# A change to a kernel

A Trainium2 kernel in raw Bass. Each change is traced through the code before it is run; then its result is given, and at the end why.

## The inputs

From the reference program:

~~~python
D_MODEL = 1024
BATCH = 1
SEQ = 256
DEPTH = 2
MEM_LEN = 256
D_RG = 1024
RG_BLOCKS = 4
RG_BLOCK = D_RG // RG_BLOCKS
RG_C = 8.0
CONV_W = 4
D_ML = 1024
ML_HEADS = 4
ML_HEAD_DIM = D_ML // ML_HEADS
ML_CHUNK = 128
D_XA = 1024
XA_HEADS = 4
XA_HEAD_DIM = D_XA // XA_HEADS
N_BRANCH = 3
N_IN = 2 * D_RG + 2 * D_ML + 2 * ML_HEADS + D_XA + N_BRANCH * D_MODEL
D_FF = 3584
N_EXPERTS = 8
TOP_K = 2
MOE_BLOCK = 128
N_DENSE = (DEPTH + 1) // 2
N_MOE = DEPTH // 2
EPS = 1e-6
GRID_W = 64
CTX_LEN = 256
HEAD_DIM = 64
ROPE_BASE = 10000.0
NORM_EPS = 1e-6
NEG_INF = -1e30
Q_BLOCK = 128
DIFF_HEADS = 4
DIFF_WIDTH = DIFF_HEADS * 2 * HEAD_DIM
NA_HEADS = 8
NA_WIDTH = NA_HEADS * HEAD_DIM
NA_MAX_ROWS = 8
NA_COLS = 16
AB_Q_COLS = DIFF_WIDTH + NA_WIDTH
AB_IN = 3 * DIFF_WIDTH + 3 * NA_WIDTH
AB_OUT = DIFF_WIDTH + NA_WIDTH
GQA_HEADS = 16
GQA_KV_HEADS = 4
GQA_GROUP = GQA_HEADS // GQA_KV_HEADS
SWA_WINDOW = 128
C_Q_COLS = GQA_HEADS * HEAD_DIM
C_KV_COLS = GQA_KV_HEADS * HEAD_DIM
def setup_inputs(seed=0):
    out = dict(first_inputs(seed))
    for name, value in second_inputs(seed + 1).items():
        if name != "x":
            out[name + "_2"] = value
    return out
def setup_inputs(seed=0):
    import zlib
    import numpy as np
    out = dict(_drawn_inputs(seed))
    spreads = {}
    factors = {'rg_b_a': 8.0,
     'rg_b_x': 4.862,
     'ml_b_i': 64.0,
     'mem_norm_g': 7.4,
     'norm_g_2': 8.0,
     'diff_lambda_2': 8.0,
     'diff_sub_g_2': 8.0,
     'na_rpb_2': 8.0,
     'attn_sinks_2': 8.0,
     'final_g_2': 32.132}
    for name, (base, spread) in spreads.items():
        noise = np.random.default_rng([zlib.crc32(name.encode()), seed]).standard_normal(out[name].shape)
        drawn = base * np.exp(spread * noise) if base else spread * noise
        out[name] = jnp.asarray(drawn.astype(out[name].dtype))
    for name, factor in factors.items():
        out[name] = (out[name] * factor).astype(out[name].dtype)
    return out
~~~

## The kernel

This version passes the check below. Parts that the changes do not touch are left out, as marked.

~~~python
import itertools
from contextlib import ExitStack
import numpy as np
import concourse.bass as bass
from concourse import mybir
ALU = mybir.AluOpType
ACT = mybir.ActivationFunctionType
F32 = mybir.dt.float32
F32R = mybir.dt.float32r
U32 = mybir.dt.uint32
AX = mybir.AxisListType.X
T = 256
# ... lines 13 to 15 left out
NEG = -1e30
# ... lines 17 to 54 left out
class Engine:
# ... lines 56 to 58 left out
    def done(self, what, *key, by=1):
        what = self.pre + what
        n = self.count[what] = self.count.get(what, 0) + by
        self.ledger.value[(what,) + key] = n
        self.newest = (what,) + key
        return self.ledger.sem(what), by
    def also(self, what, *key):
        self.ledger.value[(self.pre + what,) + key] = self.count[self.pre + what]
    def wait_ge(self, what, *key):
        what = self.pre + what
        if self.counting:
            return
        n = self.ledger.value[(what,) + key]
        if self.seen.get(what, 0) < n:
            self.eng.wait_ge(self.ledger.sem(what), n)
            self.seen[what] = n
    def frees(self, *key):
        self.ledger.handed[(self.pre,) + key] = self.newest
    def freed(self, key):
        if key is None or self.counting:
            return
        by = self.ledger.handed.get((self.pre,) + key)
        if by is not None:
            return self.wait_for(by)
        for what in ("free_a", "free_d"):
            if (self.pre + what,) + key in self.ledger.value:
                return self.wait_ge(what, *key)
        raise KeyError(key)
# ... lines 87 to 126 left out
        self.src, self.kb, self.nc, self.split, self.phase = src, kb, nc, split, phase
        self.n = self.s = self.key = self.slot = self.turn = self.before = self.after = self.h = self.l = self.raw = self.end = None
class Stage:
    def __init__(self, name, form, evac, w, kb, c0, ncols, src, ready=(), norm=None, n0=0, n=T, **more):
        self.name, self.form, self.evac, self.w, self.kb, self.c0, self.ncols = name, form, evac, w, kb, c0, ncols
        self.src, self.ready, self.norm, self.n0, self.n, self.more = src, ready, norm, n0, n, more
    def items(self, t):
        if self.form == "rows":
            return [2 * t, 2 * t + 1]
        if self.form == "tok":
            tbs = self.more["tbs"]
            return [t * len(tbs) + j for j in range(len(tbs))]
        return list(range(8))
class Rotation:
    def __init__(self):
        self.at, self.had, self.place, self.before, self.held = {}, {}, {}, {}, set()
    def take(self, key, choices, hold=False):
        for _ in choices:
            i = choices[self.at.get(choices, 0) % len(choices)]
            self.at[choices] = self.at.get(choices, 0) + 1
            if i not in self.held:
                break
        else:
            raise RuntimeError("all are held")
        self.place[key], self.before[key] = i, self.had.get(i)
        self.had[i] = key
        if hold:
            self.held.add(i)
    def let(self, key):
        self.held.discard(self.place[key])
# ... lines 157 to 163 left out
class Plan:
    def __init__(self, io, mem, v):
        self.io = io
        self.units, self.tiles, self.tile, self.stage = [], [], {}, {}
        self.region, self.phase, self.by_split = [], 0, {}
        self.banks, self.tmp, self.pp, self.pt = Rotation(), Rotation(), Rotation(), Rotation()
# ... lines 170 to 172 left out
        self.bgc, self.ppc, self.ptc, self.tmpc, self.tmpg = BG, TMP4, (0, 1), TMP4, TMP4
        self.ready, self.scored = set(), set()
        self.small = {}
# ... lines 176 to 183 left out
    def put(self, *unit, cost=0.0):
        self.units.append(unit)
        self.clock += cost or COST.get(unit[0], 0.0)
    def add_tile(self, key, src, kb, nc, split=True, slot=None, after=()):
        t = Tile(src, kb, nc, split, self.phase)
        t.n, t.key, t.slot, t.after = len(self.tiles), key, slot, after
# ... lines 190 to 198 left out
    def bank(self, key, choices=None, hold=False):
        choices = choices or FG
        if all(i in self.banks.held for i in choices):
            choices = ALL
        self.banks.take(key, choices, hold)
    def swap(self):
        mine = self.tiles, self.tile, self.banks, self.tmp, self.by_split
        self.tiles, self.tile, self.banks, self.tmp, self.by_split = self.other
        self.other = mine
    def lin(self, g, t, after=None):
# ... lines 209 to 211 left out
        for i in g.items(t):
            self.block(g, t, i, after)
    def begin(self, g, t):
        self.stage[g.name] = g
        tile = self.weight((g.name, t), g.w, g.c0 // 256 + t, g.kb)
        for i in g.items(t):
            tile.end = (g.name, i)
    def block(self, g, t, i, after=None, side=None):
        n = T if side is not None else g.n
# ... lines 221 to 227 stand in the diff
            self.put("lin", g.name, t, i, part, parts, side, cost=cost)
            if part == parts - 1 and side != 0:
                self.soon()
                if side == 1:
                    self.banks.let((g.name, i))
                if g.evac in ("conv_rg", "conv_ml"):
                    self.late += [[1, ("cva", g.name, i)], [2, ("cvd", g.name, i)]]
                if g.evac == "branch" and g.more["br"] == 2:
                    self.late += [[1, ("mga", g.more["l"], i)], [2, ("mgd", g.more["l"], i)]]
                if after is not None:
                    after(i)
# ... lines 239 to 249 left out
    def rest(self, tiles, after=None):
# ... lines 251 to 256 left out
    def until(self, done, fill=False):
        while not all(x in self.ready for x in done):
            if not self.weave() and not (fill and self.fill()):
                self.clock = max(self.clock, min([c.at for c in self.live] or [0.0])) + 0.01
    def gap(self, us, fill=False):
        end = self.clock + us
# ... lines 263 to 274 left out
    def lin_all(self, g, after=None):
# ... lines 276 to 299 left out
    def follow(self, name):
        def after(i):
            self.squares(name, i, i + 1)
            if i:
                self.sums(name, i - 1, i)
            if i == 7:
                self.sums(name, 7, 8)
        return after
    def modulation(self, n, slots=None, after=()):
        for _ in range(min(n, len(self.ada))):
            l, q = self.ada.pop(0)
            for j in range(2):
                t = self.weight(("ada", l, q, j), self.io["ada_w"][l], 2 * q + j, split=False,
                                slot=slots.pop(0) if slots else None, after=after)
                t.end = ("ada", l, q)
            self.put("loads", ("ada", l, q, 1))
            self.asked.append((l, q))
    def modulate(self):
        if not self.asked:
            return False
        l, q = self.asked.pop(0)
        self.bank(("ada", l, q), self.bgc, True)
        self.put("ada", l, q)
        self.unturned.append((l, q))
        return True
    def turn_one(self):
        some = self.copied is not None or bool(self.unturned)
# ... lines 327 to 330 left out
        if self.unturned:
            self.copied = self.unturned.pop(0)
            self.put("adac", *self.copied)
            self.banks.let(("ada",) + self.copied)
        return some
    def fill(self):
        if self.clock < self.fill_at:
            return False
        if self.copied is not None or len(self.unturned) > 1:
            return self.turn_one()
        if len(self.banks.held) > 4:
            return False
        if not self.asked:
            self.modulation(1, [0, 1])
        self.fill_at = self.clock + 6.0
# ... lines 346 to 352 stand in the diff
                while hd > 1 and f"n1.{hd - 2}" not in self.scored:
                    yield 0.5
                t = self.add_tile(("bias", hd), self.io["bias"][hd], 1, 512, split=False, slot=10 + hd % 2,
                                  after=() if hd > 1 else [("ps", "v", f"d0.{i}") for i in range(4)] + [("ps", "v", f"n0.{i}") for i in range(8)])
# ... lines 357 to 384 stand in the diff
                yield 1.5
            self.bank(("v", name), self.bgc)
            self.put("v", name, cost=2 * u)
            self.pt.let(("pt", name))
            yield 1.5
            if sub:
                self.tmp.take(("tmp", name, "sub"), self.tmpc, True)
                self.put("sub0", name)
                yield 1.5
                self.bank(("sub", name), self.bgc, True)
                self.put("sub1", name)
                yield 1.5
# ... lines 397 to 423 left out
    def weave(self):
        while self.side and len(self.live) < self.lanes:
            self.live.append(self.side.pop(0))
        some = False
        for c in list(self.live):
            if c.at > self.clock:
                continue
            some = True
# ... lines 432 to 437 left out
    def drain(self, lanes=2, fill=False, then=None):
        self.soon(True)
        had, ahead = (self.bgc, self.lanes), 0
        self.bgc, self.lanes = ALL, lanes
# ... lines 442 to 446 left out
                self.clock = max(self.clock, min(c.at for c in self.live)) + 0.01
        self.bgc, self.lanes = had
RINGS = (NRAW, NRAW + len(RING2), NRAW)
def place_tiles(tiles, mem, v):
    had, turns, n = {}, {}, 0
    for t in tiles:
        m = t.kb * t.nc
        if t.slot is None:
            t.slot = n % RINGS[t.phase]
            n += 1
        t.turn = turns[t.slot] = turns.get(t.slot, 0) + 1
        t.before = had.get(t.slot)
        if t.phase == 1 and t.slot >= NRAW and (t.before is None or t.before.phase == 0):
            t.after = [("p_hi", "mg1", 7), ("lo", "mg1", 3), ("ps", "br2_1", 7)]
        had[t.slot] = t
        t.raw = v.raws[t.slot][:, 0:m].rearrange("p (k n) -> p k n", n=t.nc)
        if t.split:
            t.h, t.l = (mem[x][:, t.s % NHL, 0:m].rearrange("p (k n) -> p k n", n=t.nc) for x in ("WH", "WL"))
def splits_ahead(units, tiles, tile):
    at, need, newest, by_s = {}, {}, -1, []
    for pos, (kind, *args) in enumerate(units):
        if kind == "lin":
            at[args[0], args[2]] = pos
        elif kind in ("ada", "if", "router", "pair"):
            at[(kind, *args)] = pos
        elif kind == "mga" and args[1] == 7:
            at["pair", f"mg{args[0]}"] = pos
# ... lines 474 to 500 left out
def first_order(p):
    io = p.io
# ... lines 503 to 519 left out
    for l in range(2):
# ... lines 521 to 550 left out
        def rg_chain(l=l):
            for k0 in range(0, 8, 2):
                for step, wait in enumerate((7.0, 5.0, 4.0)):
                    p.put("rgc", l, k0, step)
                    yield wait
# ... lines 556 to 565 left out
        def rows(l=l):
# ... lines 567 to 620 left out
        if l == 0:
# ... lines 622 to 629 left out
            def end():
                p.drain()
                p.apply("mem1")
            swiglu_order(p, "ffn", io["ffn_w1"][0], io["ffn_w3"][0], "ffn_w2_0", 3584, h, (p2, p1), dict(norm="f0"), "addx",
                         hooks={1: lambda: p.put("memload", 1), 3: begin, "end": end}, after=p.follow("x1"))
# ... lines 635 to 666 left out
        while hd not in p.ml_done:
# ... lines 668 to 670 left out
def ml_chain(p, l, hd):
    waits = (3.0, 2.0, 2.0, 1.0, 7.0, 3.0, 5.0)
    for step in range(7):
        if step in (0, 1, 5):
            p.bank(("ml", l, hd, step), p.bgc, step == 1)
        if step == 3:
            p.bank(("ml", l, hd, 3, "n"), p.bgc, True)
            p.bank(("ml", l, hd, 3, "d"), p.bgc, True)
        p.put("ml", l, hd, step, cost=(0.86, 1.72, 0.0, 2.6, 0.0, 0.86, 0.0)[step])
        if step == 2:
            p.banks.let(("ml", l, hd, 1))
        if step == 4:
            p.banks.let(("ml", l, hd, 3, "n"))
# ... lines 684 to 690 stand in the diff
    for i, (g, nfb) in enumerate(groups):
        hid = hids[i % len(hids)]
        if i in hooks:
# ... lines 694 to 700 stand in the diff
            p.lin(s1, t)
            p.lin(s3, t)
            p.turn_one()
        if second:
            p.lin_all(second.pop())
        second.append(Stage(f"{name}c{i}", "rows", evac, p.io[f"{w2}.{i}"], nfb, 0, D, hid, each=s3.name, n=n, **more))
    if "end" in hooks:
        hooks["end"]()
    p.lin_all(second.pop(), after)
def experts_order(p, part):
    io, out = p.io, []
    def put(*u):
        out.append(u + (part,))
# ... lines 714 to 723 left out
        t.end = ("up", part, e, j, which)
# ... lines 725 to 734 left out
        t.end = ("dn", part, e, j)
# ... lines 736 to 781 left out
def second_order(p):
    io = p.io
# ... lines 784 to 829 left out
    p.ppc, p.ptc = tuple(range(10, 16)), (10, 11, 12, 13)
# ... lines 831 to 842 left out
    p.lanes, p.bgc = 5, ALL
# ... lines 844 to 846 left out
    p.lanes, p.bgc = 2, BG
    p.ppc, p.ptc, p.tmpc = (20, 21), (20, 21), (0, 1)
    for i in range(4):
        p.head(f"d1.{i}", 512, members=2, sub=True, kind="diff", part=1, i=i)
    for hd in range(8):
        p.head(f"n1.{hd}", 512, bias=True, kind="near", part=1, hd=hd)
    p.norm("c0.1", src="CTX", tmp="G01", gn=(0, 1, 1), dst="HP", n0=0, of="wab0")
    p.lin_all(Stage("wab0", "rows", "res", io["w_out_ab"], 8, 0, D, "HP", norm="ab0", gate=(0, 0, 1)), p.follow("c0.1"))
    p.put("gains", 0, 1)
    p.gap(2.0)
    p.root("c0.1")
    p.gap(5.0)
    p.apply("c0.1")
    p.gap(3.0)
    p.norm("c1.0", src="CTX", tmp="G5v", gn=(1, 0, 1), dst="HC", of="g0cc2")
    def heads_done():
# ... lines 863 to 869 stand in the diff
    p.root("c1.0")
    wab = Stage("wab1", "rows", "res", io["w_out_ab"], 8, 0, D, "HP", norm="ab1", gate=(0, 0, 0))
    x = p.follow("x0.1")
    p.lin(wab, 0, x)
    p.lin(wab, 1, x)
    p.apply("c1.0")
    p.modulation(2, [12, 13, 14, 15], [("lo", "ab1", 3)])
    p.lin(wab, 2, x)
    p.lin(wab, 3, x)
    p.root("x0.1")
# ... lines 880 to 890 stand in the diff
    ck = Stage("ck", "rows", "f32", w, 8, D, 512, "HP", n=512, dst="G5", **both)
    cv = Stage("cv", "tok", "ctok", w, 8, D + 512, 256, "HP", tbs=(0, 1, 2, 3), **both)
    cq = Stage("cq", "rows", "f32", w, 8, 0, D, "HP", dst="Q8", norm="x1.0")
    first = [(cv, 0), (ck, 0), (ck, 1)]
    p.root("x1.0")
    p.early(first[0:2])
    p.apply("x1.0")
    p.early(first[2:3])
    p.rest(first)
    for blk in range(4):
        p.rope(f"ck{blk}", buf="G5", blk=blk, n0=T, stage="ck")
    p.ppc, p.ptc = tuple(range(30, 39)), (30, 31, 32, 33)
    p.tmpc, p.lanes = TMP4, 4
# ... lines 904 to 920 left out
        t.end = ("wc", j, 7)
# ... lines 922 to 944 left out
    swiglu_order(p, "g1", io["ffn_w1_2"][1], io["ffn_w3_2"][1], "ffn_w2_2_1", 2816, "HP", ("HD0", "HD1"), dict(norm="x1.1"), "res",
                 after=p.follow("final2"), gate=(1, 1, 0))
    p.root("final2")
    p.apply("final2")
def views(mem):
# ... lines 950 to 964 left out
    F, G = mem["F"], mem["G"]
    v.buf = {f"F{i}": F[i] for i in range(8)}
    v.buf.update({f"G{i}": G[i] for i in range(6)})
    v.buf["X"], v.buf["CTX"] = mem["X"], mem["CTX"]
    for i in (4, 5):
        v.buf[f"G{i}v"] = G[i].rearrange("p a n -> p (a n)").rearrange("p (k n) -> p k n", n=T)
    v.buf["Q8"] = G[0].rearrange("p a n -> p (a n)").rearrange("p (k n) -> p k n", n=T)
    v.pair = {n: Pair(*mem["P"][i]) for i, n in enumerate(("h", "p1", "p2"))}
    v.pair["HP"] = Pair(*mem["HP"])
    v.pair["HC"] = Pair(*(x[:, :, T:2 * T] for x in mem["HP"]))
    v.pair["HD0"], v.pair["HD1"] = (Pair(*(x[:, :, i * T:i * T + T] for x in mem["HD"])) for i in range(2))
# ... lines 976 to 981 stand in the diff
    v.V1 = PQ[:, 0:1024].rearrange("p (t n) -> p t n", t=4)
    def pp(i):
        if i < 10:
            return f5[:, i, :]
        if i < 20:
            return PQ[:, 2048 + 256 * (i - 10):2304 + 256 * (i - 10)]
        if i < 30:
            return PQ[:, 512 * (i - 20):512 * (i - 19)]
        return G[1][:, i - 30, :] if i < 34 else PQ[:, 1024 + 512 * (i - 34):1536 + 512 * (i - 34)]
    def pt(i):
# ... lines 992 to 999 left out
    v.pp, v.pt = pp, pt
# ... lines 1001 to 1007 left out
    v.rows = lambda name: P("ml_rows", name)[0:4, :]
    rows = mem["R"][:, 0, :], F[0][:, 5, :], F[0][:, 6, :], mem["R"][:, 1, :], mem["R"][:, 2, :], F[0][:, 7, :]
# ... lines 1010 to 1075 left out
SCALE = {"mem": 1.0 / 16, "diff": 0.125, "near": 0.125, "swa": 0.125}
# ... lines 1077 to 1091 left out
def tensor_program(nc, T_, pe, plan, mem, v):
    PS = mem["PS"]
    ident, ones = v.C("ident"), v.C("one").to_broadcast([128, 128])
    def bank(key):
        pe.freed(plan.banks.before[key])
        return PS[:, plan.banks.place[key], :]
# ... lines 1098 to 1112 left out
    def lin(name, t, i, part, parts, side=None):
        g, w = plan.stage[name], weight((name, t))
        for ready in g.ready:
            pe.wait_ge(*ready)
# ... lines 1117 to 1120 left out
        out, norm = PS[:, plan.banks.place[name, i], :], g.norm
# ... lines 1122 to 1140 left out
        for j, (lh, ll, rh, rl) in enumerate(pairs):
            if norm:
                pe.wait_ge("lo", norm, ks[j] // 2)
            if "each" in g.more:
                pe.wait_ge("hid_lo", g.more["each"], ks[j])
            first, end = j == 0 and part == 0, j == len(pairs) - 1 and part == parts - 1
# ... lines 1147 to 1151 left out
    def kout(name, j, i):
# ... lines 1153 to 1156 left out
        pe.wait_ge("lo", g.norm, j)
# ... lines 1158 to 1167 left out
        tmp = scratch_of(plan, name)
# ... lines 1169 to 1186 left out
    def turned(l, q):
        mrow, out = mem["MROW"], bank(("turn", l, q))
        consts()
        pe.wait_ge("free_a", "ada", l, q)
# ... lines 1191 to 1200 left out
        spec = plan.heads[name]
        head_ready(spec)
        ps = bank(("s", name, qb, m))[:, 0:spec["nk"]]
# ... lines 1204 to 1208 left out
                tile = plan.tile["bias", spec["hd"]]
# ... lines 1210 to 1216 left out
        spec = plan.heads[name]
# ... lines 1218 to 1224 left out
    def vv(name):
        spec = plan.heads[name]
        nkb, out = spec["nk"] // 128, bank(("v", name))
        pt = v.pt(plan.pt.place["pt", name])
        for qb in range(spec["qbs"]):
            pe.wait_ge("free_a", "t", name, qb)
# ... lines 1231 to 1241 left out
        spec = plan.ropes[name]
# ... lines 1243 to 1257 left out
    def acol(l):
        out = bank(("acol", l))
        pe.wait_ge("rows", l, "m")
# ... lines 1261 to 1263 left out
    def ml(l, hd, step):
        W, F = v.ml_rows(hd), mem["F"]
        if step == 0:
            pe.wait_ge("rows", l, "m")
# ... lines 1268 to 1280 left out
        elif step == 3:
            bn, bd = bank(("ml", l, hd, 3, "n")), bank(("ml", l, hd, 3, "d"))
            pe.wait_ge("free_d", "ml", l, hd, 1)
# ... lines 1284 to 1296 left out
    def router():
        w, h, out = weight(("router",)), v.pair["h"], bank(("router",))[0:8, 0:T]
        for k in range(8):
            pe.wait_ge("lo", "f1", k // 2)
# ... lines 1301 to 1321 left out
    def tt(q, tb):
        out = bank(("tt", q, tb))
        pe.wait_ge("nrm", "f1", 3)
# ... lines 1325 to 1327 left out
    def gather(e, step, part):
        if part == 0 and e == 0:
# ... lines 1330 to 1333 left out
            if step > 2:
                pe.wait_ge("free_d", "tt", 2, 1)
# ... lines 1336 to 1346 left out
        src = (v.TTh, v.TTl)[(step - 1) // 2]
# ... lines 1348 to 1354 left out
    def up(e, j, which, part):
        key = ("up", part, e, j, which)
        w = weight(key)
        for i in range(8):
            pe.wait_ge("free_a", "g", part, e - e % 2, i)
        out = bank(key)[:, 0:256]
        product(out, [(v.xg(e, 0, k), v.xg(e, 1, k), w.h[:, k, :], w.l[:, k, :]) for k in range(8)]).then_inc(*pe.done("ps", *key))
    def turn(e, j, part):
        out, tm = bank(("tr", part, e, j)), mem["TMP1"][:, plan.tmp.place["tmp", "moe", part, e, j], :]
        pe.wait_ge("free_d", "up", part, e, j, 1)
# ... lines 1365 to 1368 left out
    def down(e, j, part):
        w, (oh, ol) = weight(("dn", part, e, j)), v.hs(e, j)
        pe.wait_ge("free_d", "tr", part, e, j)
# ... lines 1372 to 1413 left out
        if kind in do:
# ... lines 1415 to 1418 left out
def scalar_program(nc, S, ac, plan, mem, v):
# ... lines 1420 to 1422 left out
    def bank(key):
        return PS[:, plan.banks.place[key], :]
    def tile(key, upto):
        while state["split"] < upto:
            t = plan.by_split[state["split"]]
            state["split"] += 1
            if t.s >= NHL:
                ac.wait_ge("ps", *plan.by_split[t.s - NHL].end)
            ac.wait_ge(f"land{t.slot}", t.turn)
            m = t.kb * t.nc
            S.activation(mem["WH"][:, t.s % NHL, 0:m], v.raws[t.slot][:, 0:m], ACT.Copy).then_inc(*ac.done("w_hi", t.s))
    def tmp(key, n=T):
        return tmp2(mem, plan.tmp.place[key])[:, 0:n] if state["phase"] == 9 else mem["TMP1"][:, plan.tmp.place[key], 0:n]
# ... lines 1436 to 1445 left out
        spec = plan.norms[name]
# ... lines 1447 to 1453 left out
    def napp(name):
        spec = plan.norms[name]
# ... lines 1456 to 1463 left out
        for j in range(4):
            ks = slice(2 * j, 2 * j + 2)
            t = v.blocks(spec["tmp"], 2 * j, 2 * j + 2)
            ac.wait_ge("nrm", name, j)
# ... lines 1468 to 1475 left out
    def lin(name, t, i, part, parts, side=None):
# ... lines 1477 to 1479 left out
        ps, kind = bank((name, i))[:, 0:g.n], g.evac
        if kind == "f32" and i % 2:
            ac.wait_ge("ps", name, i)
            S.activation(buf[g.more["dst"]][:, i, 0:g.n], ps, ACT.Copy).then_inc(*ac.done("free_a", name, i))
        elif kind == "conv_rg":
            l = g.more["l"]
            ac.wait_ge("ps", name, i)
            S.activation(F[3][:, i, :], ps, ACT.Identity, bias=P(f"conv_rg_b{l}", i), scale=P(f"conv_rg_w{l}", 24 + i)).then_inc(
                *ac.done("cv_0", name, i))
        elif kind == "gelu":
            ac.wait_ge("ps", name, i)
            S.activation(F[4][:, i, :], ps, ACT.Gelu_apprx_tanh).then_inc(*ac.done("free_a", name, i))
        elif kind == "tanh_r":
# ... lines 1493 to 1495 left out
            S.activation(F[5][:, i, :], ps, ACT.Tanh, bias=H(f"rg_b_a{l}", i), scale=0.5).then_inc(*ac.done("free_a", name, i))
            ac.wait_ge("lam")
            ac.wait_ge("free_a", name, i)
            s_ = mem["LAMS"][:, 8 * l + i:8 * l + i + 1]
            S.activation(F[0][:, i, :], F[5][:, i, :], ACT.Tanh, bias=s_, scale=s_).then_inc(*ac.done("rg_t", l, i))
        elif kind == "tanh_i":
            l = g.more["l"]
            ac.wait_ge("ps", name, i)
            S.activation(F[6][:, i, :], ps, ACT.Tanh, bias=H(f"rg_b_x{l}", i), scale=0.5).then_inc(*ac.done("free_a", name, i))
        elif kind == "conv_ml":
# ... lines 1506 to 1511 left out
            S.activation(tmp(("tmp", name, i)), ps, ACT.Identity, bias=P(f"conv_ml_b{l}", i), scale=P(f"conv_ml_w{l}", 24 + i)).then_inc(
                *ac.done("cv_0", name, i))
        elif kind == "og":
            ac.wait_ge("ps", name, i)
            ac.wait_ge("rgy", g.more["l"], 7)
            S.activation(F[4][:, i, :], ps, ACT.Tanh, scale=0.5).then_inc(*ac.done("free_a", name, i))
        elif kind == "gate":
            ac.wait_ge("ps", name, i)
            ac.freed(plan.tmp.before["tmp", name, i])
            b = H(f"b_merge{g.more['l']}", g.more["gi"] * 8 + i)
            S.activation(tmp(("tmp", name, i)), ps, ACT.Tanh, bias=b, scale=0.5).then_inc(*ac.done("free_a", name, i))
        elif kind == "silu":
# ... lines 1524 to 1529 stand in the diff
            if g.more["before"]:
                ac.wait_ge("ps", g.more["before"], 7)
            S.activation(hid.h[:, i, 0:g.n], tmp(("tmp", g.more["other"], i), g.n), ACT.Copy).then_inc(*ac.done("hid_hi", name, i))
    def cva(name, i):
        g = plan.stage[name]
        if g.evac == "conv_rg":
            ac.wait_ge("free_d", name, i)
            S.activation(v.pair["p1"].h[:, i, :], F[3][:, i, :], ACT.Copy).then_inc(*ac.done("cv_hi", name, i))
            return
        l, y, c = g.more["l"], tmp(("tmp", name, i)), v.pair["p2"]
# ... lines 1540 to 1543 left out
    def e(name, qb, m):
        spec = plan.heads[name]
        at, nk = plan.small[name, qb, m], spec["nk"]
        st = mem["SM"][:, at:at + 4]
        ps, scale = bank(("s", name, qb, m))[:, 0:nk], SCALE[spec["kind"]]
# ... lines 1549 to 1551 left out
        S.activation(dst, ps, ACT.Exp, bias=st[:, 1:2], scale=scale, accum_out=st[:, 2:3]).then_inc(*ac.done("exp", name, qb, m))
        ac.frees("s", name, qb, m)
        if spec["kind"] == "swa":
            S.activation(st[:, 3:4], P("sinks", spec["hd"]), ACT.Exp, bias=st[:, 1:2]).then_inc(*ac.done("sink", name, qb))
    def t(name, qb):
        spec = plan.heads[name]
# ... lines 1558 to 1561 left out
        S.activation(pt[:, 0:nkb, qb * 128:qb * 128 + 128], bank(("t", name, qb))[:, 0:spec["nk"]].rearrange("p (k n) -> p k n", n=128),
                     ACT.Copy).then_inc(*ac.done("free_a", "t", name, qb))
    def vv(name):
        out, src = result_of(v, plan.heads[name], bank(("v", name)))
        ac.wait_ge("ps", "v", name)
        S.activation(out, src, ACT.Copy).then_inc(*ac.done("free_a", "v", name))
    def sub0(name):
        spec = plan.heads[name]
        ac.wait_ge("free_a", "v", name)
# ... lines 1571 to 1577 left out
    def rgc(l, k0, step):
        if k0 == 0 and step == 0:
            ac.wait_ge("rg_t", l, 7)
            S.activation(F[5][:, :, :], F[0][:, :, :], ACT.Sqrt, scale=-1.0).then_inc(*ac.done("rg_sqrt", l))
    def row(l, step):
# ... lines 1583 to 1585 left out
        elif step == 3:
            ac.wait_ge("rows", l, "m")
            S.activation(v.rw[4], v.rw[4], ACT.Exp, scale=-1.0).then_inc(*ac.done("rows_em", l))
    def ml(l, hd, step):
        W = v.ml_rows(hd)
        if step == 0:
            ac.wait_ge("free_d", "ml", l, hd, 0)
            ac.wait_ge("free_d", "acol", l)
# ... lines 1594 to 1602 left out
    def pair(name):
        what, l = name[:-1], int(name[-1])
        src, dst = PAIRS[what]
        if what == "xa":
            for hd in range(4):
                ac.wait_ge("free_a", "v", f"mem{l}.{hd}")
# ... lines 1609 to 1612 left out
        S.activation(v.pair[dst].h[:, :, :], buf[src][:, :, :], ACT.Copy).then_inc(*ac.done("p_hi", name))
# ... lines 1614 to 1618 left out
    def mga(l, i):
        ac.wait_ge("merged", f"br2_{l}", i)
        ac.wait_ge("ps", f"br1_{l}", 7)
        S.activation(v.pair["p1"].h[:, i, :], F[7][:, i, :], ACT.Copy, scale=0.5).then_inc(*ac.done("p_hi", f"mg{l}", i))
    def h2a(name, i):
        n0 = T if name == "co" else 0
        if name == "co":
            for hd in (2 * i, 2 * i + 1):
                ac.wait_ge("free_a", "v", f"c.{hd}")
            ac.wait_ge("ps", "cv", 3)
            src = buf["Q8"][:, i, :]
        else:
# ... lines 1631 to 1637 left out
            else:
                for hd in (2 * i - 8, 2 * i - 7):
                    ac.wait_ge("free_a", "v", f"n{p}.{hd}")
            src = buf["G0" if i < 4 else "G1"][:, i % 4, p * T:p * T + T]
        S.activation(v.pair["HP"].h[:, i, n0:n0 + T], src, ACT.Copy).then_inc(*ac.done("p_hi", name, i))
    def adac(l, q):
# ... lines 1644 to 1646 left out
        S.activation(mem["MROW"][:, :], bank(("ada", l, q)), ACT.Copy).then_inc(*ac.done("free_a", "ada", l, q))
# ... lines 1648 to 1656 left out
    def gather(e_, step, part):
        for i in (2 * step - 2, 2 * step - 1) if step else ():
# ... lines 1659 to 1665 left out
            last.then_inc(*ac.done("free_a", "g", part, e_, i))
# ... lines 1667 to 1690 left out
        state.update(split=0)
# ... lines 1692 to 1714 left out
        if kind in do:
            do[kind](*args)
def scratch_of(plan, name):
    spec = plan.norms[name]
    return spec["sq"] if "sq" in spec else spec["tmp"]
PAIRS = {"xa": ("F2", "p1"), "yrg": ("F3", "p2")}
def norm_begins(eng, plan, name, k0, k1):
    spec = plan.norms[name]
# ... lines 1723 to 1729 left out
    elif name == "mem1":
        eng.wait_ge("mem", 1)
        eng.wait_ge("lo", "xa0")
    elif name == "x1":
        eng.wait_ge("lo", "f0", 3)
    elif name in ("f0", "f1"):
# ... lines 1736 to 1743 left out
    elif name == "x0.0":
        eng.wait_ge("nrm", "final1", k1 // 2 - 1)
        eng.wait_ge("ps", "norm", "final1", 8)
    elif name == "c0.1":
        eng.wait_ge("lo", "ab0", 3)
    elif name in ("x0.1", "c1.0"):
        for hd in range(8):
            eng.wait_ge("ps", "v", f"n1.{hd}")
def vector_program(nc, V, dv, plan, mem, v):
# ... lines 1753 to 1755 left out
    add, sub, mult, mx, mn, eq = ALU.add, ALU.subtract, ALU.mult, ALU.max, ALU.min, ALU.is_equal
    def bank(key):
        return PS[:, plan.banks.place[key], :]
    def tile(key, upto):
        while state["split"] < upto:
# ... lines 1761 to 1764 left out
            V.tensor_tensor(mem["WL"][:, t.s % NHL, 0:m], v.raws[t.slot][:, 0:m], mem["WH"][:, t.s % NHL, 0:m].bitcast(F32), sub).then_inc(
                *dv.done("w_lo", t.s))
    def tmp(key, n=T):
        return tmp2(mem, plan.tmp.place[key])[:, 0:n] if state["phase"] == 9 else mem["TMP1"][:, plan.tmp.place[key], 0:n]
# ... lines 1769 to 1808 left out
        V.tensor_scalar(m, bank(("norm", name))[:, 0:T], 1.0 / D, EPS, mult, add).then_inc(*dv.done("norm_m", name))
# ... lines 1810 to 1812 left out
    def napp(name):
        spec = plan.norms[name]
        src, y = buf[spec["src"]], R[:, 1, :]
# ... lines 1816 to 1825 left out
        for j in range(5):
            if j < 4:
# ... lines 1828 to 1830 left out
                last.then_inc(*dv.done("nrm", name, j))
# ... lines 1832 to 1836 left out
            if "gn" not in spec:
                V.tensor_tensor(l_[:, ks, :], t, h[:, ks, :].bitcast(F32), sub).then_inc(*dv.done("lo", name, j - 1))
# ... lines 1839 to 1841 left out
            last.then_inc(*dv.done("lo", name, j - 1))
# ... lines 1843 to 1848 left out
    def lin(name, t, i, part, parts, side=None):
        g = plan.stage[name]
        if part == parts - 1 and side != 0:
            ps, kind = bank((name, i))[:, 0:g.n], g.evac
            if kind == "f32" and i % 2 == 0:
                dv.wait_ge("ps", name, i)
                V.tensor_copy(buf[g.more["dst"]][:, i, 0:g.n], ps).then_inc(*dv.done("free_d", name, i))
            elif kind == "vtok":
                dv.wait_ge("ps", name, i)
                V.tensor_copy(F[1][:, (i % 2) * 4 + t, :], ps).then_inc(*dv.done("free_d", name, i))
            elif kind == "vdtok":
                dv.wait_ge("ps", name, i)
                V.tensor_copy(F[0][:, (i % 2) * 4 + i // 2, :], ps).then_inc(*dv.done("free_d", name, i))
            elif kind == "gtok":
                dv.wait_ge("ps", name, i)
                V.tensor_copy(buf[f"G{g.more['dst']}"][:, i % 4, 256 * t:256 * t + 256], ps[:, 0:256]).then_inc(*dv.done("free_d", name, i))
            elif kind == "ctok":
                dv.wait_ge("ps", name, i)
                V.tensor_copy(v.V1[:, i, :], ps[:, 0:256]).then_inc(*dv.done("free_d", name, i))
            elif kind == "conv_rg":
                dv.wait_ge("cv_0", name, i)
                conv(F[3][:, i, :], ps, f"conv_rg_w{g.more['l']}", i).then_inc(*dv.done("free_d", name, i))
            elif kind == "conv_ml":
                dv.wait_ge("cv_0", name, i)
                conv(tmp(("tmp", name, i)), ps, f"conv_ml_w{g.more['l']}", i).then_inc(*dv.done("cv", name, i))
            elif kind == "branch":
                gate, br = g.more["gate"], g.more["br"]
                y = tmp(("tmp", gate, i))
                dv.wait_ge("free_a", gate, i)
                dv.wait_ge("ps", name, i)
                into = F[7][:, i, :] if br == 0 else y
                V.scalar_tensor_tensor(into, y, 1.0, ps, add, mult).then_inc(*dv.done("free_d", name, i))
                if br:
                    dv.wait_ge("free_d", name, i)
                    V.tensor_tensor(F[7][:, i, :], F[7][:, i, :], y, add).then_inc(*dv.done("merged", name, i))
                dv.frees("tmp", gate, i)
# ... lines 1885 to 1895 stand in the diff
            elif kind == "res":
                dv.wait_ge("ps", name, i)
                res(g, i, ps).then_inc(*dv.done("free_d", name, i))
    def res(g, i, ps):
        l, at, s_ = g.more["gate"]
        dv.wait_ge("free_d", "turn", l, 11 if at else 5)
        to = CTX if s_ else X
        return V.scalar_tensor_tensor(to[:, i, :], ps, v.amount(l, at, s_, i), to[:, i, :], mult, add)
    def kout(name, j, i):
        if j == 3 and i % 2:
            dv.wait_ge("ps", name, i)
            for b in (i - 1, i):
                ps = bank((name, i - 1))[:, b % 2 * T:b % 2 * T + T]
                res(plan.stage[name], b, ps).then_inc(*dv.done("free_d", name, b))
# ... lines 1910 to 1921 left out
    def turned(l, q):
        dv.wait_ge("ps", "turn", l, q)
        ps = bank(("turn", l, q))[:, 0:8].rearrange("p (n s) -> p n s", s=2)
        for s_ in range(2):
            last = V.tensor_tensor(mem["MOD"][:, l, s_, 4 * q:4 * q + 4], ps[:, :, s_], P(f"ada_b{l}", 4 * q, 4), add)
        last.then_inc(*dv.done("free_d", "turn", l, q))
    def e(name, qb, m):
        spec = plan.heads[name]
        at, nk, scale = plan.small[name, qb, m], spec["nk"], SCALE[spec["kind"]]
        st, src = mem["SM"][:, at:at + 4], bank(("s", name, qb, m))[:, 0:nk]
        dv.wait_ge("ps", "s", name, qb, m)
        dv.turn(V.reduce_max(st[:, 0:1], src, AX))
        if spec["kind"] == "swa":
            dv.turn(V.tensor_scalar(st[:, 0:1], st[:, 0:1], scale, P("sinks", spec["hd"]), mult, mx))
            scale = 1.0
        V.tensor_scalar(st[:, 1:2], st[:, 0:1], -scale, None, mult).then_inc(*dv.done("neg_max", name, qb, m))
    def n(name, qb, m):
        spec = plan.heads[name]
        at, nk = plan.small[name, qb, m], spec["nk"]
# ... lines 1941 to 1949 left out
        else:
# ... lines 1951 to 1953 left out
            V.scalar_tensor_tensor(probs, tmp(("tmp", name, qb, m), nk), st[:, 1:2], probs, mult, add).then_inc(*dv.done("probs", name, qb))
            dv.frees("tmp", name, qb, m)
    def sub2(name):
        spec = plan.heads[name]
# ... lines 1958 to 1967 left out
    def rope2(name):
# ... lines 1969 to 1971 left out
        V.tensor_tensor(tm, bank(("rope", name))[:, 0:T], v.C2("sin"), mult).then_inc(*dv.done("free_d", "rope", name))
# ... lines 1973 to 1975 left out
    def rgc(l, k0, step):
# ... lines 1977 to 1981 left out
        elif step == 1:
            dv.wait_ge("free_a", f"rgx{l}", 7)
# ... lines 1984 to 1988 left out
        else:
            dv.wait_ge("free_a", f"ay{l}", 7)
# ... lines 1991 to 1993 left out
    def row(l, step):
        rw = v.rw
        if step == 0:
# ... lines 1997 to 2000 left out
            V.tensor_scalar(rw[1], ps[0:4, T:2 * T], v.rows(2 * l + 1), None, add).then_inc(*dv.done("free_d", "if", l))
            dv.wait_ge("free_d", "if", l)
# ... lines 2003 to 2009 left out
        else:
# ... lines 2011 to 2016 left out
            V.tensor_tensor(rw[4], rw[2], rw[3], add).then_inc(*dv.done("rows", l, "m"))
    def acol(l):
        dv.wait_ge("ps", "acol", l)
        V.tensor_copy(mem["ACOL"][:, 0:8], bank(("acol", l))[:, 0:8]).then_inc(*dv.done("free_d", "acol", l))
    def ml(l, hd, step):
        W = v.ml_rows(hd)
        hv = F[5][:, 2 * hd:2 * hd + 2, :]
        if step == 0:
# ... lines 2025 to 2027 left out
            dv.wait_ge("free_d", "acol", l)
# ... lines 2029 to 2032 left out
            V.tensor_copy(W[:, 2, :], ps[:, T:2 * T]).then_inc(*dv.done("free_d", "ml", l, hd, 0))
        elif step == 2:
# ... lines 2035 to 2039 left out
            last.then_inc(*dv.done("free_d", "ml", l, hd, 1))
        elif step == 4:
# ... lines 2042 to 2050 left out
            dv.wait_ge("free_a", f"og{l}", 7)
# ... lines 2052 to 2065 left out
    def pair(name):
        src, dst = PAIRS[name[:-1]]
        h, l_ = v.pair[dst].h[:, :, :].bitcast(F32), v.pair[dst].l[:, :, :]
        dv.wait_ge("p_hi", name)
        V.tensor_tensor(l_, buf[src][:, :, :], h, sub).then_inc(*dv.done("lo", name))
    def yml(l, hd):
        k, c = slice(2 * hd, 2 * hd + 2), v.pair["p2"]
        dv.wait_ge("yml_hi", l, hd)
        V.tensor_tensor(c.l[:, k, :], F[5][:, k, :], c.h[:, k, :].bitcast(F32), sub).then_inc(*dv.done("lo", f"yml{l}", hd))
    def mgd(l, i):
        m = v.pair["p1"]
        dv.wait_ge("p_hi", f"mg{l}", i)
        made = V.scalar_tensor_tensor(m.l[:, i, :], F[7][:, i, :], 0.5, m.h[:, i, :].bitcast(F32), mult, sub)
        if i % 2:
            made.then_inc(*dv.done("lo", f"mg{l}", i // 2))
    def h2d(name, i):
        p, HP, n0 = name[2:] == "1", v.pair["HP"], T if name == "co" else 0
        src = buf["Q8"][:, i, :] if name == "co" else buf["G0" if i < 4 else "G1"][:, i % 4, p * T:p * T + T]
        dv.wait_ge("p_hi", name, i)
        made = V.tensor_tensor(HP.l[:, i, n0:n0 + T], src, HP.h[:, i, n0:n0 + T].bitcast(F32), sub)
        if i % 2:
            made.then_inc(*dv.done("lo", name, i // 2))
# ... lines 2088 to 2092 left out
        rt, ps, idx, gates, mk = mem["RT"], bank(("lg",)), mem["IDX"], mem["GT"], mem["MK"]
# ... lines 2094 to 2114 left out
        ps, fl = bank(("mkT",)), mem["RT"][0:1, 64:66]
# ... lines 2116 to 2122 left out
        ps = bank(("pos",))
# ... lines 2124 to 2130 left out
    def ttl(q, tb):
        c = slice(q * 256, q * 256 + 512)
        dv.wait_ge("tt_hi", q, tb)
        V.tensor_tensor(v.TTl[:, tb, c], bank(("tt", q, tb)), v.TTh[:, tb, c].bitcast(F32), sub).then_inc(*dv.done("free_d", "tt", q, tb))
# ... lines 2135 to 2144 left out
    def gather(e_, step, part):
        for x in (e_, e_ + 1) if step == 0 else ():
# ... lines 2147 to 2152 left out
            V.tensor_copy(v.gate_col(x), bank(("g", part, x, "gc"))[:, 0:1]).then_inc(*dv.done("free_d", "g", part, x, "gc"))
    def up(e_, j, which, part):
        if which:
            key = ("tmp", "moe", part, e_, j)
            y = mem["TMP1"][:, plan.tmp.place[key], :]
            dv.wait_ge("free_d", "g", part, e_, "gc")
            dv.wait_ge("free_a", "up", part, e_, j, 0)
# ... lines 2160 to 2162 left out
    def turn(e_, j, part):
        oh, ol = v.hs(e_, j)
        dv.wait_ge("hs_hi", part, e_, j)
        V.tensor_tensor(ol, bank(("tr", part, e_, j))[:, 0:256], oh.bitcast(F32), sub).then_inc(*dv.done("free_d", "tr", part, e_, j))
# ... lines 2167 to 2171 left out
    def finish(e_, part):
        for q in range(4):
            dv.wait_ge("ps", "fin", part, e_, q)
            V.tensor_tensor(X[:, 2 * q:2 * q + 2, :], X[:, 2 * q:2 * q + 2, :], bank(("fin", part, e_, q)).rearrange("p (k n) -> p k n", k=2),
                            add).then_inc(*dv.done("free_d", "fin", part, e_, q))
# ... lines 2177 to 2181 left out
        state.update(split=0)
# ... lines 2183 to 2204 left out
    def gains(l, i):
        dv.wait_ge("free_d", "turn", l, 9 if i else 3)
# ... lines 2207 to 2219 left out
        if kind in do:
            do[kind](*args)
def sync_program(nc, SP, sp, plan, mem, v):
    io, F = plan.io, mem["F"]
    state = {"sent": 0, "phase": 1}
    def load(t):
# ... lines 2226 to 2230 left out
        else:
            sp.wait_ge("ps", *was.end)
        for thing in t.after:
            sp.wait_ge(*thing)
        SP.dma_start(v.raws[t.slot][:, 0:t.kb * t.nc], t.src).then_inc(*sp.done(f"land{t.slot}", t.turn, by=16))
# ... lines 2236 to 2255 left out
    def iota():
        sp.wait_ge("ps", "br2_1", 7)
# ... lines 2258 to 2282 left out
        if kind in do:
            do[kind](*args)
    sp.wait_ge("nrm", "final2", 3)
# ... lines 2286 to 2291 left out
        mem = {}
# ... lines 2293 to 2322 left out
        mem["HP"] = (sb("HPH", [128, 8, 512], F32R), sb("HPL", [128, 8, 512], F32R))
# ... lines 2324 to 2328 left out
            mem["G"] = [sb(f"G{i}", [128, 4, 512], F32, s3)[:, :, :] for i in range(6)]
            mem["PQ"] = sb("PQ", [128, 3584], F32, s3)
# ... lines 2331 to 2334 left out
        plan = Plan(io, mem, v)
# ... lines 2336 to 2371 left out
    ac = (t % 64).astype(np.float32)[:, None] * inv
# ... lines 2373 to 2377 left out
def lay_out(x):
# ... lines 2379 to 2395 left out
    rows = np.zeros((128, 4), np.float32)
# ... lines 2397 to 2408 left out
    bias = np.full(full.shape, NEG, np.float32)
    bias[:, inside] = full[:, inside]
    bias = bias.reshape(8, 2, 128, T).transpose(0, 2, 1, 3)
# ... lines 2412 to 2442 left out
    io = {n: nc.dram_tensor("in_" + n.replace(".", "_"), a.shape, mybir.dt.from_np(a.dtype), kind="ExternalInput").ap() for n, a in arrays.items()}
# ... lines 2444 to 2447 left out
~~~

## The check

Each version is built for the chip and then run in the instruction-level simulator with its race detector on. The run must end, and the outputs must be finite and agree with the reference within bounds. A version can fail by a data race, a semaphore race, a deadlock, NaN or inf, wrong values, a read of memory that it has not written, or a refusal by the build. The simulator fills memory that was never written with NaN and refuses most reads of bytes that still belong to an earlier tile. The race detector takes semaphore waits and drains, with what follows from them, as order. Queue order serves between TensorE's matmuls and transposes, except in the row-tile case below; on another engine it does not order a compute instruction's write after an earlier compute instruction's read, whatever the distance. It also counts as data races, when nothing orders them, two engines on one PSUM bank and 32-partition quadrant, reads included; two matmuls from different row tiles of one tiling mode into one bank and quadrant; and two Pool instructions in which different Q7 cores both read or both write the same 16 partitions, the cores being counted from each operand's start partition. A wait on an engine's compute instruction covers its earlier compute instructions. Most reads of SBUF or PSUM bytes last written under another tensor's name are refused, padding included.

## Change 1, to the kernel above

~~~diff
--- before.py
+++ after.py
@@ -221,7 +221,7 @@
         parts = (4 if n == 512 else 2) if g.form == "rows" else 1
         if not side:
             self.bank((g.name, i), None, side == 0)
-            if g.evac in ("conv_ml", "silu", "gate"):
+            if g.evac in ("conv_ml", "silu", "silu_tanh", "gate"):
                 self.tmp.take(("tmp", g.name, i), self.tmpg)
         cost = 0.357 * n / 256 * (2 if g.form in ("diag", "dtok") else g.kb) / parts
         for part in range(parts):
@@ -346,7 +346,7 @@
         return self.modulate()
     def head(self, name, nk, qbs=2, members=1, bias=False, sub=False, **spec):
         self.heads[name] = dict(nk=nk, qbs=qbs, members=members, bias=bias, sub=sub, **spec)
-        u = 0.43 * nk / 256
+        u, roomy = 0.43 * nk / 256, spec["kind"] in ("diff", "near") and spec["part"]
         def chain():
             if spec["kind"] == "near" and bias:
                 hd = spec["hd"]
@@ -357,28 +357,32 @@
                 t.end = ("s", name, 1, 0)
                 self.put("loads", ("bias", hd))
             self.pt.take(("pt", name), self.ptc, True)
+            together = range(members) if roomy else None
             for qb in range(qbs):
-                for m in range(members):
-                    while len(self.banks.held) > 6:
-                        yield 0.3
-                    self.bank(("s", name, qb, m), self.bgc, True)
-                    self.put("s", name, qb, m, cost=2 * u if spec["kind"] == "mem" else u + 0.43 * bias)
-                    if qb == qbs - 1 and m == members - 1:
-                        self.scored.add(name)
-                    yield 1.5
-                    if m == 0:
-                        self.pp.take(("pp", name, qb), self.ppc, True)
-                    else:
-                        self.tmp.take(("tmp", name, qb, m), self.tmpc, True)
-                    self.small[name, qb, m] = 4 * (self.n["small"] % 32)
-                    self.n["small"] += 1
-                    self.put("e", name, qb, m)
-                    self.banks.let(("s", name, qb, m))
-                    yield 2.0
-                    self.put("n", name, qb, m)
-                    if m:
-                        self.tmp.let(("tmp", name, qb, m))
-                    yield 1.5
+                for some in [together] if roomy else [[m] for m in range(members)]:
+                    for m in some:
+                        while len(self.banks.held) > 6:
+                            yield 0.3
+                        self.bank(("s", name, qb, m), self.bgc, True)
+                        self.put("s", name, qb, m, cost=2 * u if spec["kind"] == "mem" else u + 0.43 * bias)
+                        if qb == qbs - 1 and m == members - 1:
+                            self.scored.add(name)
+                        yield 0.8 if roomy and m < members - 1 else 1.5
+                    for m in some:
+                        if m == 0:
+                            self.pp.take(("pp", name, qb), self.ppc, True)
+                        else:
+                            self.tmp.take(("tmp", name, qb, m), self.tmpc, True)
+                        self.small[name, qb, m] = 4 * (self.n["small"] % 32)
+                        self.n["small"] += 1
+                        self.put("e", name, qb, m)
+                        self.banks.let(("s", name, qb, m))
+                        yield 1.2 if roomy and m < members - 1 else 2.5 if roomy else 2.0
+                    for m in some:
+                        self.put("n", name, qb, m)
+                        if m:
+                            self.tmp.let(("tmp", name, qb, m))
+                        yield 0.8 if roomy and m < members - 1 else 3.5 if roomy else 1.5
                 self.bank(("t", name, qb), self.bgc)
                 self.put("t", name, qb, cost=u)
                 self.pp.let(("pp", name, qb))
@@ -684,7 +688,7 @@
             p.banks.let(("ml", l, hd, 3, "d"))
         yield waits[step]
     p.ml_done.add(hd)
-def swiglu_order(p, name, w1, w3, w2, f, src, hids, ready, evac, n=T, hooks={}, after=None, **more):
+def swiglu_order(p, name, w1, w3, w2, f, src, hids, ready, evac, n=T, hooks={}, after=None, gate_by="silu", **more):
     fb = f // 128
     groups = [(g, min(8, fb - g)) for g in range(0, fb, 8)]
     second = []
@@ -694,7 +698,7 @@
             hooks[i]()
         if second and second[-1].src == hid:
             p.lin_all(second.pop())
-        s1 = Stage(f"{name}a{i}", "rows", "silu", w1, 8, g * 128, nfb * 128, src, n=n, **ready)
+        s1 = Stage(f"{name}a{i}", "rows", gate_by, w1, 8, g * 128, nfb * 128, src, n=n, **ready)
         s3 = Stage(f"{name}b{i}", "rows", "up", w3, 8, g * 128, nfb * 128, src, n=n, other=s1.name, hid=hid,
                    before=f"{name}c{i - len(hids)}" if i >= len(hids) else None, **ready)
         for t in range(nfb // 2):
@@ -863,7 +867,7 @@
         p.until([f"d1.{i}" for i in range(4)] + [f"n1.{hd}" for hd in range(8)], True)
         p.halves("ab1", range(8), lambda i: [])
     swiglu_order(p, "g0c", io["ffn_w1_2"][0], io["ffn_w3_2"][0], "ffn_w2_2_0", 2816, "HP", ("HC",), dict(norm="c0.1"), "res",
-                 hooks={"end": heads_done}, after=p.follow("c1.0"), gate=(0, 1, 1))
+                 hooks={"end": heads_done}, gate_by="silu_tanh", after=p.follow("c1.0"), gate=(0, 1, 1))
     p.norm("x0.1", src="X", tmp="G4v", gn=(0, 1, 0), dst="HP", n0=0, of="wab1")
     p.until([("ab1", j) for j in range(4)])
     p.put("gains", 1, 0)
@@ -880,11 +884,10 @@
     while p.modulate():
         pass
     p.apply("x0.1")
-    def one_pair():
-        p.modulation(1, [0, 1])
-        p.modulate()
+    p.modulation(1, [16, 17], [("lo", "ab1", 3), ("nrm", "c1.0", 3)])
+    p.modulation(1, [16, 17])
     p.norm("x1.0", src="X", tmp="G4v", gn=(1, 0, 0), dst="HP", n0=0, of="g0xc2")
-    swiglu_order(p, "g0x", io["ffn_w1_2"][0], io["ffn_w3_2"][0], "ffn_w2_2_0", 2816, "HP", ("HD0", "HD1"), dict(norm="x0.1"), "res", hooks={i: one_pair for i in range(3)},
+    swiglu_order(p, "g0x", io["ffn_w1_2"][0], io["ffn_w3_2"][0], "ffn_w2_2_0", 2816, "HP", ("HD0", "HD1"), dict(norm="x0.1"), "res", hooks={i: p.modulate for i in range(3)},
                  after=p.follow("x1.0"), gate=(0, 1, 0))
     w = io["w_in_c"]
     both = dict(norms=("c1.0", "x1.0"), at=(T, 0))
@@ -976,6 +979,7 @@
     v.raws = [mem["RAW"][:, i, :] for i in range(NRAW)]
     v.raws += [F[i][:, :, :].rearrange("p a n -> p (a n)") for i in RING2 + (0, 1)]
     v.raws += [mem["BIAS"][:, :], mem["PQ"][:, 1024:1536]] + [G[i].rearrange("p a n -> p (a n)") for i in range(4)]
+    v.raws += [mem["PQ"][:, 0:2048], G[5].rearrange("p a n -> p (a n)")]
     f5 = F[5][:, :, :].rearrange("p (a b) n -> p a (b n)", b=2)
     f6 = F[6][:, :, :].rearrange("p (s k) n -> p s k n", s=2)
     PQ = mem["PQ"]
@@ -1524,6 +1528,10 @@
             ac.wait_ge("ps", name, i)
             ac.freed(plan.tmp.before["tmp", name, i])
             S.activation(tmp(("tmp", name, i), g.n), ps, ACT.Silu).then_inc(*ac.done("free_a", name, i))
+        elif kind == "silu_tanh":
+            ac.wait_ge("ps", name, i)
+            ac.freed(plan.tmp.before["tmp", name, i])
+            S.activation(tmp(("tmp", name, i), g.n), ps, ACT.Tanh, scale=0.5).then_inc(*ac.done("tanh", name, i))
         elif kind == "up":
             hid = v.pair[g.more["hid"]]
             ac.wait_ge("free_d", name, i)
@@ -1885,11 +1893,19 @@
             elif kind == "addx":
                 dv.wait_ge("ps", name, i)
                 V.tensor_tensor(X[:, i, :], X[:, i, :], ps, add).then_inc(*dv.done("free_d", name, i))
+            elif kind == "silu_tanh":
+                y = tmp(("tmp", name, i), g.n)
+                dv.wait_ge("tanh", name, i)
+                V.scalar_tensor_tensor(y, y, 1.0, ps, add, mult).then_inc(*dv.done("free_d", name, i))
             elif kind == "up":
                 y, hid = tmp(("tmp", g.more["other"], i), g.n), v.pair[g.more["hid"]]
-                dv.wait_ge("free_a", g.more["other"], i)
                 dv.wait_ge("ps", name, i)
-                V.tensor_tensor(y, y, ps, mult).then_inc(*dv.done("free_d", name, i))
+                if plan.stage[g.more["other"]].evac == "silu":
+                    dv.wait_ge("free_a", g.more["other"], i)
+                    V.tensor_tensor(y, y, ps, mult).then_inc(*dv.done("free_d", name, i))
+                else:
+                    dv.wait_ge("free_d", g.more["other"], i)
+                    V.scalar_tensor_tensor(y, y, 0.5, ps, mult, mult).then_inc(*dv.done("free_d", name, i))
                 dv.wait_ge("hid_hi", name, i)
                 V.tensor_tensor(hid.l[:, i, 0:g.n], y, hid.h[:, i, 0:g.n].bitcast(F32), sub).then_inc(*dv.done("hid_lo", name, i))
                 dv.frees("tmp", g.more["other"], i)
~~~

### Trace

1. The hunks in order.
   - `block`: evac `silu_tanh` also takes a TMP slot from `self.tmpg`.
   - `head`: adds `roomy` (kinds diff/near with `part` 1). Score banks `("s", name, qb, m)` of both members are taken first, then both `e`, then both `n`. Touches banks, pp, tmp and SM columns.
   - `swiglu_order`: adds `gate_by`.
   - `g0c` passes `gate_by="silu_tanh"`.
   - `one_pair` hooks go. Two `modulation(1, [16, 17])` calls come before `g0x`, the first with `after` = `("lo","ab1",3)`, `("nrm","c1.0",3)`. The hooks become `p.modulate`.
   - `views`: two more raws, `PQ[:, 0:2048]` and the whole of `G[5]`.
   - ScalarE `lin`: `silu_tanh` writes tanh(ps/2) to TMP and increments `tanh`.
   - VectorE `lin`: `silu_tanh` computes (y+1)*ps and increments `free_d`. `up` branches on the evac of the other stage.

2. Arithmetic of the new gate. y = tanh(x/2), then `scalar_tensor_tensor(y, y, 1.0, ps, add, mult)` gives (y+1)x, then `(y, y, 0.5, ps, mult, mult)` gives 0.5(tanh(x/2)+1)x times the up product. Since 0.5(1+tanh(x/2)) is sigmoid(x), this is silu(x)*up. Each VectorE instruction has one PSUM tensor and one SBUF tensor, which is legal because the Trainium skill's page "PSUM — Partial Sum Buffer" allows one PSUM tensor input. The values are right.

3. Does the bank of a `silu_tanh` block get freed too early? TensorE `freed` looks for `free_a`, then `free_d`, under the key. ScalarE now records `tanh`, not `free_a`, so the lookup falls to `free_d`, which VectorE increments after its own read. VectorE reads only after `dv.wait_ge("tanh", name, i)`, hence after the ScalarE read of that bank, so the two engines do not meet in the bank. Closed by that wait.

4. Can `up` read y before it is final? It waits `dv.wait_ge("free_d", g.more["other"], i)`, a completion wait on the same engine, as the skill asks for a same-engine read after write. ScalarE's Copy into `hid.h` waits `free_d` of the up stage. TMP reuse goes through `ac.freed(plan.tmp.before["tmp", name, i])`, and `dv.frees("tmp", g.more["other"], i)` still follows `hid_lo`. Closed.

5. Head reorder, d1.0, qb 0: s0, s1, e0, e1, n0, n1. The banks of s0 and s1 are both held until their `e`, so neither can be given away. e0 writes a pp slot and e1 a TMP slot, each held past its `n` or `t`. SM columns: `small` is set per member, 4*(n%32), so e0 and e1 use different columns, and each `n` looks up its own entry. A column returns after 32 uses, long after its `n` in the VectorE order. n1 is in place on probs after n0, as before. Its leading waits are in lines 1951 to 1953, left out.

6. Does the tmp pool run out? `tmpc` is `(0, 1)` and `lanes` is 2. Each lane holds at most one tmp at a time: member 1, let at its `n`, then `sub`. Two slots suffice. The score banks held rise from one to two per lane, so at most four for the two lanes. The value of BG is left out. When all of BG is held, `bank` falls back to ALL, and what that picks between two parts of a foreground block cannot be checked. This stays an open risk, not a finding. For n1 heads `members` is 1, and the order is unchanged.

7. Slot numbers. Bias uses `slot=10 + hd % 2`, so raws[10] is BIAS, raws[11] is `PQ[:, 1024:1536]`, and raws[12..15] are G0 to G3. The added entries are therefore 16 = `PQ[:, 0:2048]` and 17 = G5 as 2048 columns. G0 to G3 already take these ada tiles in 2048 columns, so the width fits.

8. Do slot 16 loads meet live data in PQ? pp 20 and 21 are `PQ[:, 0:1024]`, and bias slot 11 is inside 1024:1536. `("lo","ab1",3)` is VectorE's `h2d`, after `p_hi` 7 of ab1. For i=7 that follows ScalarE's `free_a` of `v` n1.6 and n1.7, and other i cover the earlier heads. All scores, bias reads and pp reads precede those. The placement of pt 20 and 21 is left out, but TensorE's read in `vv` precedes `free_a` too. Later, `V1` in columns 0:1024 is written by `ctok`, after cv's products. The g0x hooks issue the ada products before that. Slot 16 closes on `("lo","ab1",3)`.

9. Does `place_tiles` overwrite the new `after`? Only for `t.phase == 1`, whose waits name layer-one stages of the first half. Slots 12 to 15 carry their own `after` in this same part of the plan, which agrees with another phase here. The first tiles of slots 16 and 17 have `before` None, so `after` is their protection. The second call has no `after`, but its tiles wait `sp.wait_ge("ps", *was.end)` on the first pair.

10. Slot 17, G5. Who last used it? `p.norm("c1.0", src="CTX", tmp="G5v", ...)`, with `G5v` a view of G[5]. The load waits `("nrm","c1.0",3)`. What follows that increment? ScalarE `napp`, last trip j=3: `t = v.blocks(spec["tmp"], 6, 8)`, then `ac.wait_ge("nrm", name, j)`, and after it the instructions making the high half from `t`. So nrm 3 starts the ScalarE read of G5v blocks 6 and 7; it does not end it. VectorE's loop has five trips: `nrm` j=3 is incremented on the fourth, and `lo` 3 only on the fifth. The increment therefore says nothing about the last ScalarE reads, and with `gn` the VectorE lines for `lo` are left out.

11. Does anything else order that DMA after ScalarE's read? `("lo","ab1",3)` comes from `heads_done`, planned before `p.apply("c1.0")`, so it is earlier on VectorE. The tile has no `before`. Slots 12 to 15, earlier in SP order, wait only on `("lo","ab1",3)`. Ring tiles ahead of it, such as those of `wab`, wait on VectorE's `w_lo` of a tile an earlier ring turn away. `wab` reads HP with `norm="ab1"`, not HC, so its products do not need `lo` of c1.0. HC is first consumed by `cv` and `ck`, after g0x. No printed wait on SP reaches ScalarE's c1.0 reads of blocks 6 and 7.

12. The write covers all 128 partitions and all 2048 columns of G5, so it includes blocks 6 and 7 (columns 1536 to 2047). A DMA write from the SP queue and a ScalarE read of the same bytes stand unordered. It could pass in time if the issue came late, yet the detector counts semaphore order, not time.

13. Modulation bookkeeping. Two pairs are asked ahead, three hooks call `p.modulate`, and each takes one from `asked`; a hook on an empty list returns False. Before, three pairs were asked in the hooks, now two. `ada` may hold fewer at that point, and the count left is not printed.

14. Ranking. The new gate is sound through `tanh` and `free_d`, and slot 16 is sound through `lo` ab1. The certain fault among the printed lines is the G5 load released by `nrm` of c1.0 instead of something after ScalarE's reads. The fallback to ALL banks is possible only. The forecast is a data race on G5 between the ada weight DMA and ScalarE's reads of c1.0's scratch.

Verdict before the run: it fails with a data race (chance of passing: 19 in 100).

### Result

The version failed with a data race.

~~~text
RaceCondition: Single-core race (core 0)
WRITE(G5) without proper synchronization with prior op READ(G5) which is DVE instruction #2476, but this WRITE is only synchronized with DVE instructions through #2475. The current op is SDMA packets on HWDGE queue of SP (qSPDynamicHW) engines 0,1,2,3,4,5,6,7,8,9,10,11,12,13,14,15 (#618 on engine 0).
Prior Instruction I-48824 : DVE TensorScalarPtr wait:S[s_hi]>=39 out=[dt.float32r@HPL_set+2304:[[4096, 128], [1, 256]]] in=[dt.float32@G5_set+1024:[[2048, 128], [1, 256]], dt.float32@MOD_set+148:[[192, 128], [1, 1]], dt.float32@HPH_set+2304:[[4096, 128], [1, 256]]] op0=AluOpType.add reverse0=False op1=AluOpType.subtract reverse1=False apply_transpose=False is_tensor_scalar_addr=False is_scalar_tensor_tensor=True is_tensor_tensor_scan=False negate_second_output=False 
Current Instruction I-1941 :  SP DMACopy out=[dt.float32@G5_set:[[2048, 128], [1, 2048]]] in=[dt.float32@in_ada_w_set+10747904:[[2048, 128], [1, 2048]]] queue=qSPDynamicHW mode=Copy oob_is_err=True cce_op=AluOpType.bypass single_packet=False ant_dge_precooked=True  update:S[s_land17]+=16
~~~

## Trying a fix

Step 10 named this wait. VectorE #2476 reads G5+1024, block 4, and writes HPL+2304, block 4 of HC: a `lo` instruction issued after `nrm` 3, likely the #2475 reached. Blocks 4 to 7 remain to be read; only `lo` 3 ends them.

~~~diff
--- before.py
+++ after.py
@@ -885,5 +885,5 @@
         pass
     p.apply("x0.1")
-    p.modulation(1, [16, 17], [("lo", "ab1", 3), ("nrm", "c1.0", 3)])
+    p.modulation(1, [16, 17], [("lo", "ab1", 3), ("lo", "c1.0", 3)])
     p.modulation(1, [16, 17])
     p.norm("x1.0", src="X", tmp="G4v", gn=(1, 0, 0), dst="HP", n0=0, of="g0xc2")
~~~

`lo` 3 of c1.0 comes on VectorE's fifth trip, after its last reads of G5, and its wait on `hi` likely covers ScalarE's reads too. The norm is applied earlier in the plan, so a deadlock is unlikely. `ck` writes G5 only after the ada products in TensorE order. What remains is a second fault hidden by this one: the fallback to ALL banks, or slot 16 in PQ. Chance of passing: 80 in 100.

The patched version passed the check.

The pass confirms that `("lo", "c1.0", 3)` closes the race and runs without a deadlock; the patched version was not run on a chip. It cures the fault and keeps both early pairs. It gives up the overlap of these loads with c1.0's last `lo` work, for slot 16 too, which lies in PQ and has no need of that wait. Linking #2475 to `nrm` 3, and ScalarE's reads to the wait on `hi`, were guesses at left-out lines. No other printed load shows the slip.

## Why change 1 failed

The deciding rule is the one stated in the check: a wait on an engine's compute instruction covers that engine's compute instructions up to its increment and no later ones. Before the change these lines were safe because `one_pair` loaded its tiles into slots 0 and 1, and no weight load went into G5.

A chip could be harmed too: engines run independently and synchronize only through semaphores (the Trainium skill, architecture page), so ada weights may replace scratch not yet read. No run on a chip is shown.

The trace in hindsight. The forecast of a data race on G5 was right, and step 10 decided it. The pair differs, though: steps 11, 12 and 14 name ScalarE's reads (11 and 12 those of blocks 6 and 7), while the message names VectorE's read of block 4. Step 10 had the loop order but left VectorE's reads open. Its ScalarE pair rests on left-out lines and is likely also unordered in the failing version; the patched version likely lacks it. Step 9 left the phase open; the message's ordering through #2475 suggests that the printed `after` was in force, and the pass with that `after` alone changed agrees. The pass settles, in the simulator, step 6's doubt about the fallback to ALL.

To carry over. When a write is let into a buffer that other engines read, check that its waits cover, directly or through a chain of waits, the last read on each of those engines (here `lo` 3); the increment that publishes the data (`nrm` 3) does not cover the reads that come after it.
